# A change to a kernel

A Trainium2 kernel in raw Bass. Each change is traced through the code before it is run; then its result is given, and at the end why.

## The inputs

From the reference program:

~~~python
D_MODEL = 1024
BATCH = 1
SEQ = 512
DEPTH = 1
CHUNK = 64
Q_BLOCK = 2 * CHUNK
MIX_WIDTH = D_MODEL
POOL_WIDTH = MIX_WIDTH // 2
POOL_WINDOWS = (2, 4, 8, 16)
POOL_GROUP = POOL_WIDTH // len(POOL_WINDOWS)
ATTN_WIDTH = MIX_WIDTH - POOL_WIDTH
ATTN_HEADS = 8
HEAD_DIM = ATTN_WIDTH // ATTN_HEADS
IN_WIDTH = POOL_WIDTH + 3 * ATTN_WIDTH + ATTN_HEADS
PEER_HEADS = 8
PEER_KEYS = 128
PEER_EXPERTS = PEER_KEYS * PEER_KEYS
PEER_QUERY = 256
PEER_TOPK = 16
PEER_TOKEN_BLOCK = 128
EPS = 1e-6
kernel_name = "hybrid_pool_fox_peer_block"
_drawn_inputs = setup_inputs
def setup_inputs(seed: int = 0) -> dict:
    key = jax.random.key(seed)
    ks = jax.random.split(key, 16)
    f32 = jnp.float32
    nrm = lambda k, shape, s: jax.random.normal(k, shape, f32) * s
    return {
        "x": jax.random.normal(ks[0], (BATCH, SEQ, D_MODEL), f32),
        "norm1_g": 1.0 + nrm(ks[1], (DEPTH, D_MODEL), 0.02),
        "w_in": nrm(ks[2], (DEPTH, D_MODEL, IN_WIDTH), D_MODEL ** -0.5),
        "b_forget": jax.random.uniform(ks[3], (DEPTH, ATTN_HEADS), f32, 1.0, 4.0),
        "q_norm_g": 1.0 + nrm(ks[4], (DEPTH, ATTN_HEADS, HEAD_DIM), 0.02),
        "k_norm_g": 1.0 + nrm(ks[5], (DEPTH, ATTN_HEADS, HEAD_DIM), 0.02),
        "w_pool": nrm(ks[6], (DEPTH, len(POOL_WINDOWS), POOL_GROUP, POOL_GROUP), POOL_GROUP ** -0.5),
        "pool_scale": 1.0 + nrm(ks[7], (DEPTH, POOL_WIDTH), 0.02),
        "w_out": nrm(ks[8], (DEPTH, MIX_WIDTH, D_MODEL), MIX_WIDTH ** -0.5),
        "norm2_g": 1.0 + nrm(ks[9], (DEPTH, D_MODEL), 0.02),
        "w_query": nrm(ks[10], (DEPTH, D_MODEL, PEER_HEADS * PEER_QUERY), D_MODEL ** -0.5),
        "peer_sub_keys": nrm(ks[11], (DEPTH, 2, PEER_KEYS, PEER_QUERY // 2), (PEER_QUERY // 2) ** -0.5),
        "expert_u": nrm(ks[12], (DEPTH, PEER_EXPERTS, D_MODEL), D_MODEL ** -0.5),
        "expert_v": nrm(ks[13], (DEPTH, PEER_EXPERTS, D_MODEL), PEER_HEADS ** -0.5),
    }
def setup_inputs(seed=0):
    import zlib
    import numpy as np
    out = dict(_drawn_inputs(seed))
    spreads = {}
    factors = {'q_norm_g': 17.762, 'k_norm_g': 17.301, 'pool_scale': 8.341, 'norm2_g': 12.949}
    for name, (base, spread) in spreads.items():
        noise = np.random.default_rng([zlib.crc32(name.encode()), seed]).standard_normal(out[name].shape)
        drawn = base * np.exp(spread * noise) if base else spread * noise
        out[name] = __import__('jax').numpy.asarray(drawn.astype(out[name].dtype))
    for name, factor in factors.items():
        out[name] = (out[name] * factor).astype(out[name].dtype)
    return out
~~~

## The kernel

This version passes the check below. Parts that the changes do not touch are left out, as marked.

~~~python
import concourse.bass as bass
from concourse import mybir
from contextlib import ExitStack
F32 = mybir.dt.float32
F32R = mybir.dt.float32r
U32 = mybir.dt.uint32
ALU = mybir.AluOpType
ACT = mybir.ActivationFunctionType
AX = mybir.AxisListType
P = 128
T = 512
D = 1024
KD = D // P
TB = T // P
HEADS, DH = 8, 64
WINDOWS = (2, 4, 8, 16)
PH = 8
TOPK = 16
NKEY = 128
NCH = 128
PAD = 16
EPS = 1e-6
LOWEST = -3.0e38
VALUES = (0, 1, 5, 6)
F_W = 2
QK_W = (3, 4) + tuple(range(7, 13))
POOL_W, OUT_W, EARLY_W = 13, 17, 25
UP_EARLY = 4
QUERY_W = EARLY_W + UP_EARLY
RAW, SPLIT = 2, 2
ROUND_Q, ROUND_U = 4, 8
ROUND_W = ROUND_Q + ROUND_U
ROUNDS = 2 * PH // ROUND_Q
UP_RETR = ROUNDS * ROUND_U
SOFT_TURNS = (1, 1, 1)
UP_SOFT = 2 * sum(SOFT_TURNS)
UP_GATE = 16
UP_REST = 6
STORED = UP_EARLY + UP_RETR + UP_SOFT + UP_GATE + UP_REST
SOFT_W = QUERY_W + ROUNDS * ROUND_W
GATE_W = SOFT_W + UP_SOFT
REST_W = GATE_W + UP_GATE
EXP_W = REST_W + UP_REST
U_LAG = SOFT_W - (UP_EARLY + UP_RETR)
BODIES = NCH - STORED >> 1
GROUP = 4
GROUPS = T // GROUP // UP_GATE
GATE_TURNS = UP_GATE // TB // 2
PIECES = 4
PIECE = NCH // PIECES
C_ID, C_MASK, C_IOTA, C_BLOCK, C_ONES, C_CNT, C_EPS = 0, 128, 256, 384, 512, 640, 704
N_CONST = 705
G1, G2, QG, KG, PS, BF = 0, 8, 16, 20, 24, 28
N_VEC = 29
def program(nc, xT, wst, vecs, consts, w_pool, keysT, uT, v, out):
    g_dram = nc.dram_tensor("gates_dram", (NCH, P, T), F32, kind="Internal").ap()
    a_dram = nc.dram_tensor("a_dram", (STORED, P, T), F32, kind="Internal").ap()
    f_dram = nc.dram_tensor("forget_dram", (HEADS, T), F32, kind="Internal").ap()
    ctx = ExitStack()
    with ctx:
        def sb(name, shape, dt=F32, where=ctx):
            return where.enter_context(nc.sbuf_tensor(name, shape, dt))
        def sem(name):
            return ctx.enter_context(nc.semaphore(name))
        cst = sb("cst", [P, N_CONST])
        vec = sb("vec", [P, N_VEC])
        x = sb("x", [P, KD, T])
        hh = sb("hh", [P, KD, T], F32R)
        hl = sb("hl", [P, KD, T], F32R)
# ... lines 70 to 76 left out
        rinv = sb("rinv", [P, T], where=norms)
        norms.close()
        slotT = sb("slotT", [P, 3, T])
        mixers = ExitStack()
        mh = sb("mh", [P, KD, T], F32R, mixers)
        ml = sb("ml", [P, KD, T], F32R, mixers)
        qn = sb("qn", [P, 4, T], where=mixers)
        kn = sb("kn", [P, 4, T], where=mixers)
        vs = sb("vs", [P, TB, T], where=mixers)
        pr = sb("pr", [P, 2, TB, T], where=mixers)
        pT = sb("pT", [P, 2, 1280], where=mixers)
        nf = sb("nf", [P, 2, T], where=mixers)
        zc = sb("zc", [P, 2, T], where=mixers)
        sq = sb("sq", [P, 2, T], where=mixers)
        pad = sb("pad", [P, 3, PAD + T], where=mixers)
        pm = sb("pm", [P, T], where=mixers)
        newt = sb("newt", [P, T], where=mixers)
        fg = sb("fg", [HEADS, 3, T], where=mixers)
        rmax = sb("rmax", [P, 2, TB], where=mixers)
        nmax = sb("nmax", [P, 2, TB], where=mixers)
        rsum = sb("rsum", [P, 2, TB], where=mixers)
        rrec = sb("rrec", [P, 2, TB], where=mixers)
# ... lines 99 to 138 left out
        bank = [ctx.enter_context(nc.psum_tensor(f"bank{i}", [P, T], F32)) for i in range(8)]
        GP = 2
        SS, PV = 2, 3
        S_BANK, PT_BANK = 4, 6
        ident = cst[:, C_ID:C_ID + P]
# ... lines 144 to 147 left out
        in_consts, in_pool, in_keys = sem("in_consts"), sem("in_pool"), sem("in_keys")
        in_x = [sem(f"in_x{i}") for i in range(4)]
        raw_in = [sem(f"raw_in{i}") for i in range(RAW)]
        w_hi, w_lo, w_used = sem("w_hi"), sem("w_lo"), sem("w_used")
        sq_ready, sq_used = sem("sq_ready"), sem("sq_used")
        var_ready, ln_ready, root_ready = sem("var_ready"), sem("ln_ready"), sem("root_ready")
        h_ready, h_hi, h_lo = sem("h_ready"), sem("h_hi"), sem("h_lo")
        g_ready, g_hi, g_lo = sem("g_ready"), sem("g_hi"), sem("g_lo")
        early_scaled, early_done = sem("early_scaled"), sem("early_done")
        zc_ready, zc_used, v_saved = sem("zc_ready"), sem("zc_used"), sem("v_saved")
        f_taken, f_abs, f_ln, f_done, f_stored = (sem("f_taken"), sem("f_abs"), sem("f_ln"), sem("f_done"),
                                                  sem("f_stored"))
        nf_in = [sem("nf_in0"), sem("nf_in1")]
        s_ready, s_masked, e_ready, p_scaled = sem("s_ready"), sem("s_masked"), sem("e_ready"), sem("p_scaled")
# ... lines 162 to 177 left out
        stored = sem("stored")
        FREE_BANKS, FREE_SC, FREE_OH, FREE_A, FREE_V, FREE_W, FREE_Y, FREE_SUM = 2, 4, 2, 16, 2, 2, 2 * KD, KD
        def score(h, at=(0, 0, 3, 5)):
            return [(k, "score", (h, b)) for b, k in enumerate(at)] + [(6, "scale", h)]
        def head(h, n, *more):
            inner = list(more) + score(h + 1) + [(1, "transpose", (h, 2))]
            return [("transpose", (h, 0), []), ("transpose", (h, 1), []),
                    ("proj", n, sorted(inner, key=lambda item: item[0]))]
        def sums(i):
            return [(0, "ss", i), (1, "norm", i)]
        stages = [("norm1", 0, [])] + [("proj", n, []) for n in (*VALUES[:2], F_W, QK_W[0])]
        stages += [("proj", QK_W[1], [(4, "ss", 0)]), ("norm", 0, []), ("proj", VALUES[2], []), ("ss", 1, [])]
        stages += [("norm", 1, []), ("proj", VALUES[3], []), ("proj", QK_W[2], []), ("proj", QK_W[3], score(0))]
        stages += head(0, QK_W[4], *sums(2)) + [("proj", QK_W[5], sums(3)), ("pv", 0, [])]
        stages += head(1, QK_W[6], *sums(4)) + [("pv", 1, [])]
        stages += head(2, QK_W[7], *sums(5)) + [("pv", 2, [])]
# ... lines 194 to 201 left out
        SCORED = [n for n in range(QUERY_W) for what, i, inner in stages
                  if (what, i) == ("proj", n) and any(w == "scale" for _, w, _ in inner)]
        def kind(n):
            return ("f" if n == F_W else "v" if n in VALUES else "qk" if n in QK_W else "pool" if n < OUT_W
                    else "out")
        def z_of(n):
            return QK_W.index(n) if n in QK_W else n - POOL_W + len(QK_W)
        def bank_of(n):
            return n % 2
        def taken(n):
            return {"f": (f_taken, 1), "out": (x1_ready, n - OUT_W + 1)}.get(kind(n)) or (zc_ready, z_of(n) + 1)
        SQ_QK, SQ_OUT = KD, 2 * KD
        PT_AT = ((0, 512), (512, 384), (896, 384))
        KEY_AT = (0, 512, 896, 1152)
        block = ctx.enter_context(nc.Block())
        @block.sync
        def _(sp):
            for i in range(4):
                sp.dma_start(x[:, 2 * i:2 * i + 2, :], xT[:, 2 * i:2 * i + 2, :]).then_inc(in_x[i], 16)
                if i == 0:
                    sp.dma_start(cst[:, :], consts).then_inc(in_consts, 16)
                    sp.dma_start(vec[:, :], vecs).then_inc(in_consts, 16)
            for n in range(QUERY_W):
                if n == 4:
                    sp.dma_start(wp[:, :, :], w_pool).then_inc(in_pool, 16)
                if n == SCORED[0] - 1:
                    sp.wait_ge(f_done, 1)
                    sp.dma_start(f_dram, fg[:, 2, :]).then_inc(f_stored, 16)
                    sp.wait_ge(f_stored, 16)
                if n in SCORED:
                    h = SCORED.index(n)
                    if h >= 2:
                        sp.wait_ge(s_masked, TB * (h - 1))
                    sp.dma_start(nf[:, h % 2, :], f_dram[h:h + 1, :].broadcast_to([P, T])).then_inc(nf_in[h % 2], 16)
                if n >= RAW:
                    sp.wait_ge(w_lo, n - RAW + 1)
                sp.dma_start(raw[:, n % RAW, :], wst[n] if n < EARLY_W else uT[n - EARLY_W])\
                  .then_inc(raw_in[n % RAW], 16)
            def load_w(n, static, src):
                sp.wait_ge(w_lo, n - (RAW - 1))
                sp.dma_start(raw[:, static % RAW, :], src.rearrange("a p n -> p (a n)"))\
                  .then_inc(raw_in[static % RAW], 16)
            with sp.Fori(0, ROUNDS) as it:
                for k in range(ROUND_Q):
# ... lines 246 to 249 left out
            def load_u(n, static, row):
                load_w(n, static, uT[bass.ds(row, 1)])
# ... lines 252 to 273 left out
            def load_down(it, g, j):
                c, q = it * 2 + (g * STORED + j), it * 4 + (2 * g + j)
                sp.wait_ge(v_lo, q + 1)
                sp.dma_start(vraw[:, j, :], v[bass.ds(c, 1)].rearrange("a p n -> p (a n)")).then_inc(vraw_in[j], 16)
                sp.wait_ge(w_ready, q + 1)
                sp.dma_start(gt[:, j, :], g_dram[bass.ds(c, 1)].rearrange("a p n -> p (a n)")).then_inc(gt_in[j], 16)
                if g == 0:
                    sp.dma_start(old_a[:, j, :], a_dram[bass.ds(c, 1)].rearrange("a p n -> p (a n)"))\
                      .then_inc(at_in[j], 16)
            def body(it, last=False):
                load_down(it, 0, 0)
                load_down(it, 0, 1)
                if not last:
                    for j in range(2):
                        load_w(it * 2 + (EXP_W + 2 + j), EXP_W + j, uT[bass.ds(it * 2 + (STORED + 2 + j), 1)])
                load_down(it, 1, 0)
                load_down(it, 1, 1)
# ... lines 291 to 297 left out
        def _(pool):
            def split_lo(n, slot_raw, slot):
                pool.wait_ge(w_hi, n + 1)
                pool.tensor_tensor(wl[:, slot, :], raw[:, slot_raw, :], wh[:, slot, :].bitcast(F32), ALU.subtract)\
                    .then_inc(w_lo, 1)
            def split_v(it, g, j):
                s = 2 * g + j
                pool.wait_ge(v_hi, it * 4 + (s + 1))
                pool.tensor_tensor(vl[:, s, :], vraw[:, j, :], vh[:, s, :].bitcast(F32), ALU.subtract)\
                    .then_inc(v_lo, 1)
            for n in range(QUERY_W):
                split_lo(n, n % RAW, n % SPLIT)
            with pool.Fori(0, ROUNDS) as it:
                for k in range(ROUND_W):
                    split_lo(it * ROUND_W + (QUERY_W + k), (QUERY_W + k) % RAW, (QUERY_W + k) % SPLIT)
            with pool.Fori(0, (EXP_W - SOFT_W) // 2) as it:
                for j in range(2):
                    split_lo(it * 2 + (SOFT_W + j), (SOFT_W + j) % RAW, (SOFT_W + j) % SPLIT)
            for j in range(2):
                split_lo(EXP_W + j, (EXP_W + j) % RAW, (EXP_W + j) % SPLIT)
            pool.sem_inc(v_lo, FREE_V)
            def body(it, last=False):
                for g in range(2):
                    for j in range(2):
                        split_v(it, g, j)
                    if g == 0 and not last:
                        for j in range(2):
                            split_lo(it * 2 + (EXP_W + 2 + j), (EXP_W + j) % RAW, (EXP_W + j) % SPLIT)
            with pool.Fori(0, BODIES - 1) as it:
                body(it)
            body(BODIES - 1, last=True)
        @block.scalar
        def _(act):
            def split_hi(n, static, round_):
                act.wait_ge(raw_in[static % RAW], round_ * 16)
                if static >= SPLIT:
                    act.wait_ge(w_used, n - (SPLIT - 1))
                act.activation(wh[:, static % SPLIT, :], raw[:, static % RAW, :], ACT.Copy).then_inc(w_hi, 1)
            def square(i, src):
                if i >= 2:
                    act.wait_ge(sq_used, i - 1)
                act.activation(sq[:, i % 2, :], src, ACT.Square).then_inc(sq_ready, 1)
            roots = 0
            for what, i in in_turn:
                if what == "norm1":
                    for k in range(KD):
                        act.wait_ge(in_x[k // 2], 16)
                        square(k, x[:, k, :])
                elif what == "proj":
                    n = i
                    split_hi(n + 2, n + 2, (n + 2) // RAW + 1)
                    if kind(n) == "f":
                        act.wait_ge(f_abs, 1)
                        act.activation(fg[:, 1, :], fg[:, 1, :], ACT.Exp).then_inc(f_ln, 1)
                        act.wait_ge(f_ln, 1)
                        act.wait_ge(in_consts, 32)
                        act.activation(fg[:, 1, :], fg[:, 1, :], ACT.Ln, bias=cst[0:HEADS, C_EPS:C_EPS + 1])\
                           .then_inc(f_ln, 1)
# ... lines 356 to 366 left out
                    elif kind(n) == "out":
                        m = n - OUT_W
                        act.wait_ge(x1_ready, m + 1)
                        square(SQ_OUT + m, x[:, m, :])
                        act.wait_ge(g_ready, m + 1)
                        act.activation(mh[:, m, :], zc[:, m % 2, :], ACT.Copy).then_inc(g_hi, 1)
                elif what == "poolmix":
                    act.wait_ge(pool_prod, i + 1)
                    act.wait_ge(in_consts, 32)
                    act.activation(hh[:, i, :], bank[SS][:, :], ACT.Copy, scale=vec[:, PS + i:PS + i + 1])\
                       .then_inc(pool_hi, 1)
# ... lines 378 to 395 left out
                if what in ("norm1", "ss", "norm2"):
                    act.wait_ge(var_ready, roots + 1)
                    act.activation(root[:, :], var[:, :], ACT.Ln).then_inc(ln_ready, 1)
                    act.wait_ge(ln_ready, roots + 1)
                    act.activation(root[:, :], root[:, :], ACT.Exp, scale=-0.5).then_inc(root_ready, 1)
                    roots += 1
                if what in ("norm1", "norm2"):
                    base, dst = (0, mh) if what == "norm1" else (KD, hh)
                    for k in range(KD):
                        if what == "norm1" and k in (0, 2):
                            split_hi(k // 2, k // 2, 1)
                        act.wait_ge(h_ready, base + k + 1)
                        if what == "norm2" and k == 0:
                            act.wait_ge(w_used, EARLY_W)
                        if what == "norm2" and k in (0, 4):
                            n = EARLY_W + 2 + k // 4
# ... lines 412 to 428 left out
            def next_hi(n, static, rounds):
                split_hi(n + 2, static + 2, rounds + ((static + 2) // RAW + 1))
            def gelu(n, static, slot):
                act.wait_ge(w_used, n + 1)
                act.activation(act_a[:, slot, :], bank[static % 2][:, :], ACT.Gelu).then_inc(out_done, 1)
            def up_stored(n, static, rounds, turn, j):
                act.wait_ge(a_out[j], turn * 16 + FREE_A)
                gelu(n, static, j)
                next_hi(n, static, rounds)
                act.wait_ge(out_done, n + (FREE_BANKS + 1 - QUERY_W))
                act.dma_start(a_dram[bass.ds(turn * 2 + j, 1)].rearrange("a p n -> p (a n)"), act_a[:, j, :])\
                   .then_inc(a_out[j], 16)
            with act.Fori(0, ROUNDS) as it:
                for k in range(ROUND_Q):
                    n = QUERY_W + 3 * k
                    rounds = it * (ROUND_W // RAW)
                    act.wait_ge(w_used, it * ROUND_W + (n + 1))
                    act.activation(qh[:, k % 2, :], bank[n % 2][:, :], ACT.Copy).then_inc(out_done, 1)
                    next_hi(it * ROUND_W + n, n, rounds)
                    for j in range(2):
                        up_stored(it * ROUND_W + (n + 1 + j), n + 1 + j, rounds, it * (ROUND_U // 2) + (UP_EARLY // 2 + k), j)
                    act.wait_ge(sc_prod, it * ROUND_Q + (k + 1))
                    act.wait_ge(sc_used, it * ROUND_Q + (k + 1))
                    act.activation(sc[:, k, :, :].rearrange("p b k -> p (b k)"), bank[S_BANK + k % 2][:, :], ACT.Copy)\
                       .then_inc(sc_ready, 1)
            def ups_stored(first, turns):
                with act.Fori(0, turns) as it:
                    for j in range(2):
                        up_stored(it * 2 + (first + j), first + j, it, it + (first - U_LAG) // 2, j)
# ... lines 458 to 482 left out
            def split_v(it, g, j):
                s = 2 * g + j
                act.wait_ge(vraw_in[j], it * 32 + 16 * (g + 1))
                act.wait_ge(y_ready, it * 16 + KD * (g + 1))
                act.activation(vh[:, s, :], vraw[:, j, :], ACT.Copy).then_inc(v_hi, 1)
            def body(it, last=False):
                split_v(it, 0, 0)
                split_v(it, 0, 1)
                for j in range(2):
                    act.wait_ge(w_ready, it * 4 + (j + 1))
                    gelu(it * 2 + (EXP_W + j), EXP_W + j, j)
                    if not last:
                        next_hi(it * 2 + (EXP_W + j), EXP_W + j, it)
                split_v(it, 1, 0)
                split_v(it, 1, 1)
# ... lines 498 to 501 left out
        def _(pe):
            def three(dst, ah, al, bh, bl, start, stop):
                pe.matmul(dst, ah, bh, start=start, stop=False)
                pe.matmul(dst, ah, bl, start=False, stop=False)
                return pe.matmul(dst, al, bh, start=False, stop=stop)
            def project(dst, s, right_h, right_l, between=None, order=range(KD)):
                for k in order:
                    if between is not None:
                        between(k)
                    last = three(dst, wh[:, s, k * P:(k + 1) * P], wl[:, s, k * P:(k + 1) * P],
                                 right_h[:, k, :], right_l[:, k, :], k == order[0], k == order[-1])
                last.then_inc(w_used, 1)
            def sum_square(i, weights, start, stop):
                pe.wait_ge(sq_ready, i + 1)
                pe.matmul(bank[SS][:, :], weights, sq[:, i % 2, :], start=start, stop=stop).then_inc(sq_used, 1)
            pe.wait_ge(in_consts, 32)
            last_in_bank = {}
            def run(what, i, inner):
                if what == "norm1":
                    for k in range(KD):
                        sum_square(k, ones, k == 0, k == KD - 1)
                elif what == "proj":
                    n, kd = i, kind(i)
                    pe.wait_ge(w_lo, n + 1)
                    if kd == "v":
                        pair = VALUES.index(n)
                        pe.wait_ge(h_lo, 2 * pair + 2)
                        for b in range(TB):
                            for kk in range(2):
                                k = 2 * pair + kk
                                at, w = slice(b * P, (b + 1) * P), slice(kk * T, (kk + 1) * T)
                                last = three(bank[S_BANK + b][:, :], mh[:, k, at], ml[:, k, at],
                                             wh[:, n % SPLIT, w], wl[:, n % SPLIT, w], k == 0, k == KD - 1)
                        last.then_inc(w_used, 1)
                        return
                    if bank_of(n) in last_in_bank:
                        pe.wait_ge(*taken(last_in_bank[bank_of(n)]))
                    last_in_bank[bank_of(n)] = n
                    if n == F_W:
                        pe.wait_ge(h_lo, KD)
                    def between(k):
                        if n == OUT_W and k < 4:
                            pe.wait_ge(pool_lo, k + 1)
                        elif n == OUT_W:
                            pe.wait_ge(att_lo, 2 * (k - 4) + 2)
                        for at, w, j in inner:
                            if at == k:
                                run(w, j, [])
# ... lines 550 to 552 left out
                        sum_square(SQ_OUT + n - OUT_W - 1, ones, n == OUT_W + 1, False)
                elif what == "ss":
                    pe.wait_ge(var_ready, 1 + i)
                    sum_square(SQ_QK + i, block_ones, True, True)
                elif what == "poolmix":
                    pe.wait_ge(zc_used, 9 + i)
                    if i:
# ... lines 560 to 575 left out
                elif what == "transpose":
                    h, g = i
                    pieces = ([(0, b) for b in range(4)], [(1, b) for b in range(1, 4)], [(2, 2), (2, 3), (3, 3)])[g]
                    pe.wait_ge(p_scaled, TB * (h + 1))
                    m = 3 * h + g
                    if m >= 2:
                        pe.wait_ge(pt_saved, m - 1)
                    for at, (key, b) in enumerate(pieces):
                        last = pe.transpose(bank[PT_BANK + m % 2][:, at * P:(at + 1) * P],
                                            pr[:, h % 2, b, key * P:(key + 1) * P], ident)
                    last.then_inc(pt_ready, 1)
                elif what == "pv":
                    h = i
# ... lines 589 to 599 left out
                elif what == "early":
                    for j in range(UP_EARLY):
                        pe.wait_ge(w_lo, EARLY_W + j + 1)
                        project(bank[S_BANK + j][:, :], (EARLY_W + j) % SPLIT, mh, ml,
                                (lambda k: pe.wait_ge(g_lo, k + 1)) if j == 0 else None)
            for stage in stages:
                run(*stage)
            pe.wait_ge(h_lo, 2 * KD)
            def turn(n, static, between=None):
                pe.wait_ge(w_lo, n + 1)
                pe.wait_ge(out_done, n + (1 - QUERY_W))
                project(bank[static % 2][:, :], static % SPLIT, hh, hl, between)
            def scores(it, k):
                pe.wait_ge(in_keys, 16)
                pe.wait_ge(early_done, UP_EARLY)
                pe.wait_ge(out_done, it * ROUND_W + (FREE_BANKS + 3 * k + 1))
                pe.wait_ge(sc_ready, it * ROUND_Q + (k + 1))
                for b in range(TB):
                    last = pe.matmul(bank[S_BANK + k % 2][:, b * P:(b + 1) * P], qh[:, k % 2, b * P:(b + 1) * P],
                                     keys[:, k % 2, :], start=True, stop=True)
                last.then_inc(sc_prod, 1)
            with pe.Fori(0, ROUNDS) as it:
                for k in range(ROUND_Q):
                    for j in range(3):
                        n = QUERY_W + 3 * k + j
                        turn(it * ROUND_W + n, n)
                    scores(it, k)
            def turns(first, count):
                with pe.Fori(0, count) as it:
                    for j in range(2):
                        turn(it * 2 + (first + j), first + j)
# ... lines 631 to 643 left out
                    def frames(k):
                        group = it * (2 * GROUPS) + (GROUPS * j + k)
                        pe.wait_ge(oh_ready, group + 1)
                        pe.wait_ge(gp_used, group + 1)
                        for t in range(GROUP):
                            last = pe.matmul(bank[GP + k % 2][:, t * P:(t + 1) * P], ohb[:, k % 2, t, :],
                                             oha[:, k % 2, t, :], start=True, stop=True)
                        last.then_inc(oh_used, 1)
# ... lines 652 to 654 left out
            def down(it, g):
                pe.wait_ge(w_ready, it * 4 + (FREE_W + 2 * g + 2))
                pe.wait_ge(v_lo, it * 4 + (FREE_V + 2 * g + 2))
                for m in range(KD):
                    pe.wait_ge(y_added, it * 16 + (KD * g + m - 3 + FREE_SUM))
                    for j in range(2):
                        s, at_ = 2 * g + j, slice(m * P, (m + 1) * P)
                        last = three(bank[4 + m % 4][:, :], vh[:, s, at_], vl[:, s, at_], Wh[:, s, :], Wl[:, s, :],
                                     j == 0, j == 1)
                    last.then_inc(y_ready, 1)
# ... lines 665 to 670 left out
        def _(dve):
            base, count = 0, 0
            def lo_part(i, k, hi_done, lo_done, high, low):
                dve.wait_ge(hi_done, i + 1)
                dve.tensor_tensor(low[:, k, :], zc[:, k % 2, :], high[:, k, :].bitcast(F32), ALU.subtract)\
                   .then_inc(lo_done, 1)
            def step(instruction):
                nonlocal count
                count += 1
                instruction.then_inc(dve_done, 1)
            def fence():
                dve.wait_ge(dve_done, base + count)
            def fence_apart():
                dve.drain()
            for i in range(3):
                step(dve.memset(pad[:, i, 0:PAD], 0.0))
            dve.wait_ge(in_consts, 32)
            for i in range(4):
                dve.wait_ge(in_x[i], 16)
            roots = 0
            for what, i in in_turn:
                if what in ("norm1", "ss", "norm2"):
                    scale, eps = {"norm1": (1.0 / D, EPS), "norm2": (1.0 / D, EPS),
                                  "ss": (1.0, DH * EPS) if i % 2 == 0 else (1.0 / DH, EPS)}[what]
                    dve.wait_ge(sq_used, {"norm1": KD, "ss": SQ_QK + i + 1, "norm2": 3 * KD}[what])
                    fence()
                    dve.tensor_scalar(var[:, :], bank[SS][:, :], scale, eps, ALU.mult, ALU.add).then_inc(var_ready, 1)
# ... lines 698 to 703 left out
                    fence()
                    step(dve.scalar_tensor_tensor(rinv[:, :], newt[:, :], 1.5, root[:, :], ALU.add, ALU.mult))
                    fence()
                if what == "norm":
                    n, c = i, i // 2
                    dst, g = (qn, QG) if i % 2 == 0 else (kn, KG)
                    dve.scalar_tensor_tensor(dst[:, c, :], zc[:, n % 2, :], vec[:, g + c:g + c + 1], rinv[:, :],
                                             ALU.mult, ALU.mult).then_inc(zc_used, 1)
                    dve.wait_ge(zc_used, i + 1)
                elif what in ("norm1", "norm2"):
                    first, g, high, low = (0, G1, mh, ml) if what == "norm1" else (KD, G2, hh, hl)
                    for k in range(KD):
                        if k >= 2:
                            dve.wait_ge(h_lo, first + k - 1)
                        elif first:
                            dve.wait_ge(g_lo, KD)
                        dve.scalar_tensor_tensor(zc[:, k % 2, :], x[:, k, :], vec[:, g + k:g + k + 1], rinv[:, :],
                                                 ALU.mult, ALU.mult).then_inc(h_ready, 1)
                        if k:
                            lo_part(first + k - 1, k - 1, h_hi, h_lo, high, low)
# ... lines 724 to 729 left out
                elif what == "proj":
# ... lines 731 to 743 left out
                        fence()
                        dve.tensor_tensor_scan(fg[:, 2, :], fg[:, 0, :], fg[:, 1, :], 0.0, ALU.add, ALU.bypass)\
                           .then_inc(f_done, 1)
                    elif n == VALUES[-1]:
                        dve.wait_ge(w_used, n + 1)
                        for b in range(TB):
                            dve.tensor_copy(vs[:, b, :], bank[S_BANK + b][:, :]).then_inc(v_saved, 1)
                    elif kd == "out":
                        m = n - OUT_W
                        dve.wait_ge(w_used, n + 1)
                        dve.tensor_tensor(x[:, m, :], x[:, m, :], bank[bank_of(n)][:, :], ALU.add)\
                           .then_inc(x1_ready, 1)
                        if m == 0:
                            dve.wait_ge(zc_used, 12)
                        if m >= 2:
                            dve.wait_ge(g_lo, m - 1)
                        dve.wait_ge(x1_ready, m + 1)
                        dve.tensor_scalar(zc[:, m % 2, :], x[:, m, :], vec[:, G2 + m:G2 + m + 1], None, ALU.mult)\
                           .then_inc(g_ready, 1)
                        lo_part(m, m, g_hi, g_lo, mh, ml)
                elif what == "mean":
                    g, z = i, len(QK_W) + i
                    w = WINDOWS[g]
# ... lines 767 to 805 left out
                    dve.tensor_scalar(nmax[:, h % 2, b:b + 1], rmax[:, h % 2, b:b + 1], -1.0, None, ALU.mult)\
                       .then_inc(s_masked, 1)
                elif what == "scale":
                    h = i
                    dve.wait_ge(e_ready, TB * (h + 1))
                    step(dve.reciprocal(rrec[:, h % 2, :], rsum[:, h % 2, :]))
                    fence()
                    for b in range(TB):
                        size = (b + 1) * P
                        dve.tensor_scalar(pr[:, h % 2, b, 0:size], pr[:, h % 2, b, 0:size], rrec[:, h % 2, b:b + 1],
                                          None, ALU.mult).then_inc(p_scaled, 1)
                elif what == "pv":
                    rows = slice(DH * (i % 2), DH * (i % 2) + DH)
                    dve.wait_ge(att_hi, i + 1)
# ... lines 820 to 940 left out
            def add_up(it, g):
                for m in range(KD):
                    dve.wait_ge(y_ready, it * 16 + (FREE_Y + KD * g + m + 1))
                    dve.wait_ge(y_added, it * 16 + (KD * g + m + 1))
                    dve.tensor_tensor(x[:, m, :], x[:, m, :], bank[4 + m % 4][:, :], ALU.add).then_inc(y_added, 1)
# ... lines 946 to 951 left out
RETRIEVE_STEPS = 2 * (2 * (4 + 8 + 4 + 3) + 2 + 4 + 8 + 4 + 4 + 3 + 1 + 2 + 2 + 2)
_OUT = "out_dram"
def _constants(np):
    c = np.zeros((P, N_CONST), np.float32)
    p = np.arange(P)
    c[:, C_ID:C_ID + P] = np.eye(P)
    c[:, C_MASK:C_MASK + P] = np.where(p[None, :] <= p[:, None], 0.0, -1.0e30)
    c[:, C_IOTA:C_IOTA + P] = p[None, :]
    c[:, C_BLOCK:C_BLOCK + P] = p[:, None] // DH == p[None, :] // DH
    c[:, C_ONES:C_ONES + P] = 1.0
    for g, w in enumerate(WINDOWS):
        c[:, C_CNT + PAD * g:C_CNT + PAD * (g + 1)] = 1.0 / np.minimum(np.arange(PAD) + 1, w)
    c[:, C_EPS] = 1.0
    return c
def kernel(x, norm1_g, w_in, b_forget, q_norm_g, k_norm_g, w_pool, pool_scale, w_out,
# ... lines 967 to 973 left out
    def column_chunks(w):
        n = w.shape[1] // P
        return w.reshape(KD, P, n, P).transpose(2, 1, 0, 3).reshape(n, P, KD * P)
    wi = a["wi"][0]
    forget = np.concatenate([wi[:, 4 * T:], np.zeros((D, P - HEADS), wi.dtype)], axis=1)
    cols = column_chunks(wi[:, :4 * T])
    values = wi[:, 3 * T:4 * T].reshape(4, 2, P, T).transpose(0, 2, 1, 3).reshape(4, P, 2 * T)
    qk = [cols[o + c] for c in range(4) for o in (4, 8)]
    wst = np.concatenate([values[:2], column_chunks(forget), qk[:2], values[2:], qk[2:], cols[0:4], column_chunks(a["wo"][0]),
                          column_chunks(a["wq"][0])])
    per_channel = [a["n1"][0].reshape(8, P).T, a["n2"][0].reshape(8, P).T, a["qg"][0].reshape(4, P).T,
                   a["kg"][0].reshape(4, P).T, a["ps"][0].reshape(4, P).T,
# ... lines 986 to 999 left out
    aps = [nc.dram_tensor(n, v.shape, mybir.dt.from_np(v.dtype), kind="ExternalInput").ap() for n, v in ins.items()]
    aps.append(nc.dram_tensor(_OUT, (P, KD, T), F32, kind="ExternalOutput").ap())
# ... lines 1002 to 1005 left out
~~~

## The check

Each version is built for the chip and then run in the instruction-level simulator with its race detector on. The run must end, and the outputs must be finite and agree with the reference within bounds. A version can fail by a data race, a semaphore race, a deadlock, NaN or inf, wrong values, a read of memory that it has not written, or a refusal by the build. The simulator fills memory that was never written with NaN and refuses most reads of bytes that still belong to an earlier tile.

## Change 1, to the kernel above

~~~diff
--- before.py
+++ after.py
@@ -21,9 +21,9 @@
 PAD = 16
 EPS = 1e-6
 LOWEST = -3.0e38
-VALUES = (0, 1, 5, 6)
-F_W = 2
-QK_W = (3, 4) + tuple(range(7, 13))
+VALUES = (0, 1, 2, 3)
+F_W = 5
+QK_W = (4,) + tuple(range(6, 13))
 POOL_W, OUT_W, EARLY_W = 13, 17, 25
 UP_EARLY = 4
 QUERY_W = EARLY_W + UP_EARLY
@@ -92,6 +92,7 @@
         pm = sb("pm", [P, T], where=mixers)
         newt = sb("newt", [P, T], where=mixers)
         fg = sb("fg", [HEADS, 3, T], where=mixers)
+        rcol = sb("rcol", [P, TB], where=mixers)
         rmax = sb("rmax", [P, 2, TB], where=mixers)
         nmax = sb("nmax", [P, 2, TB], where=mixers)
         rsum = sb("rsum", [P, 2, TB], where=mixers)
@@ -153,6 +154,7 @@
         var_ready, ln_ready, root_ready = sem("var_ready"), sem("ln_ready"), sem("root_ready")
         h_ready, h_hi, h_lo = sem("h_ready"), sem("h_hi"), sem("h_lo")
         g_ready, g_hi, g_lo = sem("g_ready"), sem("g_hi"), sem("g_lo")
+        col_prod, col_ready = sem("col_prod"), sem("col_ready")
         early_scaled, early_done = sem("early_scaled"), sem("early_done")
         zc_ready, zc_used, v_saved = sem("zc_ready"), sem("zc_used"), sem("v_saved")
         f_taken, f_abs, f_ln, f_done, f_stored = (sem("f_taken"), sem("f_abs"), sem("f_ln"), sem("f_done"),
@@ -178,16 +180,18 @@
         stored = sem("stored")
         FREE_BANKS, FREE_SC, FREE_OH, FREE_A, FREE_V, FREE_W, FREE_Y, FREE_SUM = 2, 4, 2, 16, 2, 2, 2 * KD, KD
         def score(h, at=(0, 0, 3, 5)):
-            return [(k, "score", (h, b)) for b, k in enumerate(at)] + [(6, "scale", h)]
+            scores = [(k, "score", (h, b)) for b, k in enumerate(at)]
+            scales = [(at[min(b + 2, 3)], "scale", (h, b)) for b in range(TB)]
+            return scores[:3] + scales[:1] + scores[3:] + scales[1:]
         def head(h, n, *more):
             inner = list(more) + score(h + 1) + [(1, "transpose", (h, 2))]
             return [("transpose", (h, 0), []), ("transpose", (h, 1), []),
                     ("proj", n, sorted(inner, key=lambda item: item[0]))]
         def sums(i):
             return [(0, "ss", i), (1, "norm", i)]
-        stages = [("norm1", 0, [])] + [("proj", n, []) for n in (*VALUES[:2], F_W, QK_W[0])]
-        stages += [("proj", QK_W[1], [(4, "ss", 0)]), ("norm", 0, []), ("proj", VALUES[2], []), ("ss", 1, [])]
-        stages += [("norm", 1, []), ("proj", VALUES[3], []), ("proj", QK_W[2], []), ("proj", QK_W[3], score(0))]
+        stages = [("norm1", 0, [])] + [("proj", n, []) for n in VALUES] + [("columns", 0, [])]
+        stages += [("proj", QK_W[0], []), ("proj", F_W, [(4, "ss", 0)]), ("norm", 0, []), ("proj", QK_W[1], [])]
+        stages += [("proj", QK_W[2], sums(1)), ("proj", QK_W[3], score(0, (4, 4, 5, 7)))]
         stages += head(0, QK_W[4], *sums(2)) + [("proj", QK_W[5], sums(3)), ("pv", 0, [])]
         stages += head(1, QK_W[6], *sums(4)) + [("pv", 1, [])]
         stages += head(2, QK_W[7], *sums(5)) + [("pv", 2, [])]
@@ -216,11 +220,12 @@
         block = ctx.enter_context(nc.Block())
         @block.sync
         def _(sp):
-            for i in range(4):
+            def load_x(i):
                 sp.dma_start(x[:, 2 * i:2 * i + 2, :], xT[:, 2 * i:2 * i + 2, :]).then_inc(in_x[i], 16)
-                if i == 0:
-                    sp.dma_start(cst[:, :], consts).then_inc(in_consts, 16)
-                    sp.dma_start(vec[:, :], vecs).then_inc(in_consts, 16)
+            load_x(0)
+            sp.dma_start(cst[:, :], consts).then_inc(in_consts, 16)
+            sp.dma_start(vec[:, :], vecs).then_inc(in_consts, 16)
+            load_x(1)
             for n in range(QUERY_W):
                 if n == 4:
                     sp.dma_start(wp[:, :, :], w_pool).then_inc(in_pool, 16)
@@ -237,6 +242,9 @@
                     sp.wait_ge(w_lo, n - RAW + 1)
                 sp.dma_start(raw[:, n % RAW, :], wst[n] if n < EARLY_W else uT[n - EARLY_W])\
                   .then_inc(raw_in[n % RAW], 16)
+                if n == 0:
+                    load_x(2)
+                    load_x(3)
             def load_w(n, static, src):
                 sp.wait_ge(w_lo, n - (RAW - 1))
                 sp.dma_start(raw[:, static % RAW, :], src.rearrange("a p n -> p (a n)"))\
@@ -343,9 +351,14 @@
                     for k in range(KD):
                         act.wait_ge(in_x[k // 2], 16)
                         square(k, x[:, k, :])
+                        act.wait_ge(g_ready, k + 1)
+                        act.activation(hh[:, k, :], zc[:, k % 2, :], ACT.Copy).then_inc(g_hi, 1)
+                        if k in (3, 7):
+                            split_hi(k // 4, k // 4, 1)
                 elif what == "proj":
                     n = i
-                    split_hi(n + 2, n + 2, (n + 2) // RAW + 1)
+                    if n >= 2:
+                        split_hi(n + 2, n + 2, (n + 2) // RAW + 1)
                     if kind(n) == "f":
                         act.wait_ge(f_abs, 1)
                         act.activation(fg[:, 1, :], fg[:, 1, :], ACT.Exp).then_inc(f_ln, 1)
@@ -368,7 +381,7 @@
                         m = n - OUT_W
                         act.wait_ge(x1_ready, m + 1)
                         square(SQ_OUT + m, x[:, m, :])
-                        act.wait_ge(g_ready, m + 1)
+                        act.wait_ge(g_ready, KD + m + 1)
                         act.activation(mh[:, m, :], zc[:, m % 2, :], ACT.Copy).then_inc(g_hi, 1)
                 elif what == "poolmix":
                     act.wait_ge(pool_prod, i + 1)
@@ -402,8 +415,8 @@
                 if what in ("norm1", "norm2"):
                     base, dst = (0, mh) if what == "norm1" else (KD, hh)
                     for k in range(KD):
-                        if what == "norm1" and k in (0, 2):
-                            split_hi(k // 2, k // 2, 1)
+                        if what == "norm1" and k in (0, 4):
+                            split_hi(2 + k // 4, 2 + k // 4, 2)
                         act.wait_ge(h_ready, base + k + 1)
                         if what == "norm2" and k == 0:
                             act.wait_ge(w_used, EARLY_W)
@@ -445,12 +458,13 @@
                     act.wait_ge(w_used, it * ROUND_W + (n + 1))
                     act.activation(qh[:, k % 2, :], bank[n % 2][:, :], ACT.Copy).then_inc(out_done, 1)
                     next_hi(it * ROUND_W + n, n, rounds)
-                    for j in range(2):
-                        up_stored(it * ROUND_W + (n + 1 + j), n + 1 + j, rounds, it * (ROUND_U // 2) + (UP_EARLY // 2 + k), j)
+                    turn = it * (ROUND_U // 2) + (UP_EARLY // 2 + k)
+                    up_stored(it * ROUND_W + (n + 1), n + 1, rounds, turn, 0)
                     act.wait_ge(sc_prod, it * ROUND_Q + (k + 1))
                     act.wait_ge(sc_used, it * ROUND_Q + (k + 1))
                     act.activation(sc[:, k, :, :].rearrange("p b k -> p (b k)"), bank[S_BANK + k % 2][:, :], ACT.Copy)\
                        .then_inc(sc_ready, 1)
+                    up_stored(it * ROUND_W + (n + 2), n + 2, rounds, turn, 1)
             def ups_stored(first, turns):
                 with act.Fori(0, turns) as it:
                     for j in range(2):
@@ -520,26 +534,33 @@
                 if what == "norm1":
                     for k in range(KD):
                         sum_square(k, ones, k == 0, k == KD - 1)
+                        if k == 1:
+                            run("proj", VALUES[0], [])
+                elif what == "columns":
+                    pe.wait_ge(col_ready, 1)
+                    for b in range(TB):
+                        last = pe.transpose(bank[SS][:, b * P:(b + 1) * P], rinv[:, b * P:(b + 1) * P], ident)
+                    last.then_inc(col_prod, 1)
                 elif what == "proj":
                     n, kd = i, kind(i)
                     pe.wait_ge(w_lo, n + 1)
                     if kd == "v":
                         pair = VALUES.index(n)
-                        pe.wait_ge(h_lo, 2 * pair + 2)
+                        pe.wait_ge(g_lo, 2 * pair + 2)
                         for b in range(TB):
                             for kk in range(2):
                                 k = 2 * pair + kk
                                 at, w = slice(b * P, (b + 1) * P), slice(kk * T, (kk + 1) * T)
-                                last = three(bank[S_BANK + b][:, :], mh[:, k, at], ml[:, k, at],
+                                last = three(bank[S_BANK + b][:, :], hh[:, k, at], hl[:, k, at],
                                              wh[:, n % SPLIT, w], wl[:, n % SPLIT, w], k == 0, k == KD - 1)
                         last.then_inc(w_used, 1)
                         return
                     if bank_of(n) in last_in_bank:
                         pe.wait_ge(*taken(last_in_bank[bank_of(n)]))
                     last_in_bank[bank_of(n)] = n
-                    if n == F_W:
-                        pe.wait_ge(h_lo, KD)
                     def between(k):
+                        if n == QK_W[0]:
+                            pe.wait_ge(h_lo, k + 1)
                         if n == OUT_W and k < 4:
                             pe.wait_ge(pool_lo, k + 1)
                         elif n == OUT_W:
@@ -553,6 +574,7 @@
                         sum_square(SQ_OUT + n - OUT_W - 1, ones, n == OUT_W + 1, False)
                 elif what == "ss":
                     pe.wait_ge(var_ready, 1 + i)
+                    pe.wait_ge(col_ready, 2)
                     sum_square(SQ_QK + i, block_ones, True, True)
                 elif what == "poolmix":
                     pe.wait_ge(zc_used, 9 + i)
@@ -576,11 +598,11 @@
                 elif what == "transpose":
                     h, g = i
                     pieces = ([(0, b) for b in range(4)], [(1, b) for b in range(1, 4)], [(2, 2), (2, 3), (3, 3)])[g]
-                    pe.wait_ge(p_scaled, TB * (h + 1))
                     m = 3 * h + g
                     if m >= 2:
                         pe.wait_ge(pt_saved, m - 1)
                     for at, (key, b) in enumerate(pieces):
+                        pe.wait_ge(p_scaled, TB * h + b + 1)
                         last = pe.transpose(bank[PT_BANK + m % 2][:, at * P:(at + 1) * P],
                                             pr[:, h % 2, b, key * P:(key + 1) * P], ident)
                     last.then_inc(pt_ready, 1)
@@ -601,9 +623,10 @@
                     for j in range(UP_EARLY):
                         pe.wait_ge(w_lo, EARLY_W + j + 1)
                         project(bank[S_BANK + j][:, :], (EARLY_W + j) % SPLIT, mh, ml,
-                                (lambda k: pe.wait_ge(g_lo, k + 1)) if j == 0 else None)
+                                (lambda k: pe.wait_ge(g_lo, KD + k + 1)) if j == 0 else None)
             for stage in stages:
-                run(*stage)
+                if stage[:2] != ("proj", VALUES[0]):
+                    run(*stage)
             pe.wait_ge(h_lo, 2 * KD)
             def turn(n, static, between=None):
                 pe.wait_ge(w_lo, n + 1)
@@ -623,7 +646,8 @@
                     for j in range(3):
                         n = QUERY_W + 3 * k + j
                         turn(it * ROUND_W + n, n)
-                    scores(it, k)
+                        if j == 1:
+                            scores(it, k)
             def turns(first, count):
                 with pe.Fori(0, count) as it:
                     for j in range(2):
@@ -685,10 +709,19 @@
             for i in range(3):
                 step(dve.memset(pad[:, i, 0:PAD], 0.0))
             dve.wait_ge(in_consts, 32)
-            for i in range(4):
-                dve.wait_ge(in_x[i], 16)
             roots = 0
+            def times_gain(i, g, high, low):
+                k = i % KD
+                if i % KD >= 2:
+                    dve.wait_ge(g_lo, i - 1)
+                dve.tensor_scalar(zc[:, k % 2, :], x[:, k, :], vec[:, g + k:g + k + 1], None, ALU.mult)\
+                   .then_inc(g_ready, 1)
+                lo_part(i, k, g_hi, g_lo, high, low)
             for what, i in in_turn:
+                if what == "norm1":
+                    for k in range(KD):
+                        dve.wait_ge(in_x[k // 2], 16)
+                        times_gain(k, G1, hh, hl)
                 if what in ("norm1", "ss", "norm2"):
                     scale, eps = {"norm1": (1.0 / D, EPS), "norm2": (1.0 / D, EPS),
                                   "ss": (1.0, DH * EPS) if i % 2 == 0 else (1.0 / DH, EPS)}[what]
@@ -704,6 +737,8 @@
                     fence()
                     step(dve.scalar_tensor_tensor(rinv[:, :], newt[:, :], 1.5, root[:, :], ALU.add, ALU.mult))
                     fence()
+                if what == "norm1":
+                    dve.sem_inc(col_ready, 1)
                 if what == "norm":
                     n, c = i, i // 2
                     dst, g = (qn, QG) if i % 2 == 0 else (kn, KG)
@@ -715,8 +750,8 @@
                     for k in range(KD):
                         if k >= 2:
                             dve.wait_ge(h_lo, first + k - 1)
-                        elif first:
-                            dve.wait_ge(g_lo, KD)
+                        else:
+                            dve.wait_ge(g_lo, first + KD)
                         dve.scalar_tensor_tensor(zc[:, k % 2, :], x[:, k, :], vec[:, g + k:g + k + 1], rinv[:, :],
                                                  ALU.mult, ALU.mult).then_inc(h_ready, 1)
                         if k:
@@ -744,10 +779,6 @@
                         fence()
                         dve.tensor_tensor_scan(fg[:, 2, :], fg[:, 0, :], fg[:, 1, :], 0.0, ALU.add, ALU.bypass)\
                            .then_inc(f_done, 1)
-                    elif n == VALUES[-1]:
-                        dve.wait_ge(w_used, n + 1)
-                        for b in range(TB):
-                            dve.tensor_copy(vs[:, b, :], bank[S_BANK + b][:, :]).then_inc(v_saved, 1)
                     elif kd == "out":
                         m = n - OUT_W
                         dve.wait_ge(w_used, n + 1)
@@ -755,12 +786,16 @@
                            .then_inc(x1_ready, 1)
                         if m == 0:
                             dve.wait_ge(zc_used, 12)
-                        if m >= 2:
-                            dve.wait_ge(g_lo, m - 1)
                         dve.wait_ge(x1_ready, m + 1)
-                        dve.tensor_scalar(zc[:, m % 2, :], x[:, m, :], vec[:, G2 + m:G2 + m + 1], None, ALU.mult)\
-                           .then_inc(g_ready, 1)
-                        lo_part(m, m, g_hi, g_lo, mh, ml)
+                        times_gain(KD + m, G2, mh, ml)
+                elif what == "columns":
+                    dve.wait_ge(col_prod, 1)
+                    dve.tensor_copy(rcol[:, :], bank[SS][:, :].rearrange("p (b t) -> p b t", b=TB)[:, :, 0])\
+                       .then_inc(col_ready, 1)
+                    dve.wait_ge(col_ready, 2)
+                    for b in range(TB):
+                        dve.tensor_scalar(vs[:, b, :], bank[S_BANK + b][:, :], rcol[:, b:b + 1], None, ALU.mult)\
+                           .then_inc(v_saved, 1)
                 elif what == "mean":
                     g, z = i, len(QK_W) + i
                     w = WINDOWS[g]
@@ -806,14 +841,13 @@
                     dve.tensor_scalar(nmax[:, h % 2, b:b + 1], rmax[:, h % 2, b:b + 1], -1.0, None, ALU.mult)\
                        .then_inc(s_masked, 1)
                 elif what == "scale":
-                    h = i
-                    dve.wait_ge(e_ready, TB * (h + 1))
-                    step(dve.reciprocal(rrec[:, h % 2, :], rsum[:, h % 2, :]))
-                    fence()
-                    for b in range(TB):
-                        size = (b + 1) * P
-                        dve.tensor_scalar(pr[:, h % 2, b, 0:size], pr[:, h % 2, b, 0:size], rrec[:, h % 2, b:b + 1],
-                                          None, ALU.mult).then_inc(p_scaled, 1)
+                    h, b = i
+                    size = (b + 1) * P
+                    dve.wait_ge(e_ready, TB * h + b + 1)
+                    step(dve.reciprocal(rrec[:, h % 2, b:b + 1], rsum[:, h % 2, b:b + 1]))
+                    fence()
+                    dve.tensor_scalar(pr[:, h % 2, b, 0:size], pr[:, h % 2, b, 0:size], rrec[:, h % 2, b:b + 1],
+                                      None, ALU.mult).then_inc(p_scaled, 1)
                 elif what == "pv":
                     rows = slice(DH * (i % 2), DH * (i % 2) + DH)
                     dve.wait_ge(att_hi, i + 1)
@@ -979,7 +1013,7 @@
     cols = column_chunks(wi[:, :4 * T])
     values = wi[:, 3 * T:4 * T].reshape(4, 2, P, T).transpose(0, 2, 1, 3).reshape(4, P, 2 * T)
     qk = [cols[o + c] for c in range(4) for o in (4, 8)]
-    wst = np.concatenate([values[:2], column_chunks(forget), qk[:2], values[2:], qk[2:], cols[0:4], column_chunks(a["wo"][0]),
+    wst = np.concatenate([values, qk[:1], column_chunks(forget), qk[1:], cols[0:4], column_chunks(a["wo"][0]),
                           column_chunks(a["wq"][0])])
     per_channel = [a["n1"][0].reshape(8, P).T, a["n2"][0].reshape(8, P).T, a["qg"][0].reshape(4, P).T,
                    a["kg"][0].reshape(4, P).T, a["ps"][0].reshape(4, P).T,
~~~

### Trace

1. Hunks, in order.
- Constants: `VALUES = (0, 1, 2, 3)`, `F_W = 5`, `QK_W = (4,) + tuple(range(6, 13))`.
- New `rcol` [128, 4], 16 bytes per partition; new semaphores `col_prod`, `col_ready`.
- `score` emits one `"scale"` per (head, block); `stages` is reordered with a `"columns"` stage.
- Sync: `x` loads interleaved with the constants and `raw` loads.
- Scalar: `norm1` also makes `hh` from `zc` and splits weights 0 and 1; weights 2 and 3 are split in the second half.
- Scalar, `out`: `g_ready` offset by `KD`. In the rounds, the `sc` copy moves between the two `up_stored` calls.
- Tensor: value projections read `hh`/`hl`; projection 0 runs inside `norm1`; `columns` transposes `rinv` into `bank[SS]`; `ss`, `transpose`, `early`, `scores` get changed waits or places.
- Vector: `times_gain`, `columns`, per-block `scale`, changed `g_lo` waits.
- Host: `wst` concatenation order.

2. Host order against indices. `values` fills 0..3, `qk[:1]` is 4, forget is 5, `qk[1:]` has seven entries at 6..12, `cols[0:4]` is 13..16. `QK_W` is (4, 6, 7, 8, 9, 10, 11, 12), so `z_of` gives 0..7 in `qk` order. The layout agrees.

3. `zc` in `norm1`. Does a gain write overwrite a slot still being read? At k=0 and 1 the slots are new. At k=2 the wait is `g_lo >= 1`; that increment belongs to `lo_part(0)`, which itself waited `g_hi >= 1`, so ScalarE's read of slot 0 is over too. At k=7 the wait is `g_lo >= 6`. The second pass starts with `dve.wait_ge(g_lo, first + KD)`, which is 8 for norm1 and 16 for norm2. `out` adds 8 more `g_lo` increments, so 16 is reachable. Closed by those totals.

4. First trips with projection 0 inside `norm1`. TensorE does `sum_square` 0 and 1, then waits `w_lo >= 1` and `g_lo >= 2`. ScalarE reaches `split_hi(0, 0, 1)` after `square(3)`, which needs `sq_used >= 2`; both sums are done. The raw 0 load has no wait in front of it. `square(4)` needs `sq_used >= 3`, which follows projection 0. At k=7 weight 1 is split. No cycle here.

5. Weights 2 and 3. `split_hi(2, 2, 2)` needs `w_used >= 1` and `raw_in[0] >= 32`; `split_hi(3, 3, 2)` needs `w_used >= 2`, met once TensorE runs projection 1, which needs `w_lo >= 2` and `g_lo >= 4`. TensorE does not wait on `h_lo` there. Then `proj` for n=2 splits 4, n=3 splits 5, n=4 splits 6, n=5 splits 7. The `if n >= 2` guard leaves no weight split twice or missed.

6. `columns`. The writer of `rinv` is the vector chain ended by `fence()`, and only then comes `dve.sem_inc(col_ready, 1)`. Transposing `rinv` puts the token on the partition; every row of `rinv` is alike through the ones matmul, so column 0 of each 128-column group gives `rcol[:, b]`. `tensor_copy` reads PSUM on VectorE, which is legal. `col_prod` sits on the last transpose; the Trainium skill's TensorE page states that matmuls complete in program order, so the value banks 4..7 are complete as well. The next write of `bank[SS]` waits `col_ready >= 2`. Closed.

7. Banks 0 and 1. Projection 4 is first in bank 0 and 5 first in bank 1; 6 waits `zc_ready >= 1`, 7 waits `f_taken >= 1`, 8 waits `zc_ready >= 2`. Projection 4 waits `h_lo >= k + 1` through `between`; the call that passes it is left out. The counts are sound.

8. The forget projection moved from 2 to 5. Does the sync queue's gate still fit? The unchanged line is `if n == SCORED[0] - 1:` followed by `sp.wait_ge(f_done, 1)`. `SCORED` lists projections with a `"scale"` inner item. The first is `("proj", QK_W[3], score(0, (4, 4, 5, 7)))`, and `QK_W[3]` is 8. So the gate stands at n=7, ahead of that trip's `sp.dma_start(raw[:, n % RAW, :], ...)`. Weight 7 is not loaded until `f_done` is 1. Weights 0..6 are issued before it.

9. Who makes `f_done`? Only the vector `tensor_tensor_scan(fg[:, 2, :], fg[:, 0, :], fg[:, 1, :], ...)` in the forget branch. Its input `fg[:, 1, :]` is ScalarE's Exp and then Ln. Part of the vector branch is left out, but the scan's input comes through the `f_ln` handoff, so the scan must follow ScalarE's Ln.

10. ScalarE at `proj` with n=5. The first statement is `split_hi(n + 2, n + 2, (n + 2) // RAW + 1)`, that is `split_hi(7, 7, 4)`. It waits `raw_in[1] >= 64`. Loads into slot 1 are n=1, 3, 5, 7, sixteen each, so only 48 is available without load 7. Only after that come `act.wait_ge(f_abs, 1)`, Exp and Ln.

11. The ring: ScalarE waits for load 7 before Exp and Ln; the sync queue waits for `f_done` before load 7; VectorE's scan waits for Ln before `f_done`. Could another queue issue load 7? The loop `for n in range(QUERY_W)` on sync is the only one that issues load 7, and its queue is sequential. Could the split be satisfied by something else? `raw_in[1]` has no other increment before the loop ends. In the earlier version the forget projection was 2, ScalarE split 4 there, and load 4 preceded the gate at 7, so Ln ran freely. With `F_W = 5`, n+2 is exactly 7 and the gate closes on itself.

12. Remaining places. Per-block `scale`: `e_ready >= TB*h + b + 1`, reciprocal of one column, `fence()`, multiply; the totals stay at 4 per head. `transpose` waits `TB*h + b + 1` before its piece, and its largest b gives the old total. In the rounds, `scores` is issued after the second turn and needs `out_done` from the `qh` copy; ScalarE's `sc` copy comes after the first `up_stored`, and the third turn needs the `out_done` of the query copy. These agree. The score lines and the `in_turn` construction are left out; the ring in step 11 needs only that ScalarE handles the forget projection by the printed branch.

13. Weighing. The races and values examined close. The ring holds on every schedule, because each of its members is program order on one queue plus a semaphore with a single source. The forecast is that the run stops early, with sync waiting on `f_done`, ScalarE on `raw_in[1]` and VectorE on the logarithm.

Verdict before the run: it deadlocks (chance of passing: 4 in 100).

### Result

The version deadlocked.

~~~text
DeadlockException: Deadlock detected!
simulate(): machine quiescent with 24 timeline(s) still parked — deadlock:
  core 0 I-2948: parked on SemWait { wait: SyncWait { sync_type: semaphore, id: 110, ant_name: Some("w_lo"), wait_mode: sem_ge_imm, wait_value: Some(8), wait_reg: None }, receive_overhead_ns: 12 }
  core 0 I-5062: parked on SemWait { wait: SyncWait { sync_type: semaphore, id: 132, ant_name: Some("f_ln"), wait_mode: sem_ge_imm, wait_value: Some(2), wait_reg: None }, receive_overhead_ns: 7 }
  core 0 I-712: parked on SemWait { wait: SyncWait { sync_type: semaphore, id: 109, ant_name: Some("w_hi"), wait_mode: sem_ge_imm, wait_value: Some(8), wait_reg: None }, receive_overhead_ns: 35 }
[cut]
~~~

## Trying a fix

Step 11 found this ring. In the cut message, `w_hi` 8 is GpSimd's `split_lo` of weight 7, `w_lo` 8 TensorE's projection 7, and `f_ln` 2 likely VectorE awaiting Ln. The gate must follow load 7 yet precede head 0's `nf` load, so it moves to `SCORED[0]`.

~~~diff
--- before.py
+++ after.py
@@ -230,5 +230,5 @@
                 if n == 4:
                     sp.dma_start(wp[:, :, :], w_pool).then_inc(in_pool, 16)
-                if n == SCORED[0] - 1:
+                if n == SCORED[0]:
                     sp.wait_ge(f_done, 1)
                     sp.dma_start(f_dram, fg[:, 2, :]).then_inc(f_stored, 16)
~~~

Load 7 now needs only `w_lo` at 6, so `raw_in[1]` reaches 64 and Exp, Ln and the scan can finish. Load 8 waits behind the gate, but ScalarE first asks for it at projection 6, after Ln. The `nf` load still follows `f_stored`, and no count or space changes. The later `s_masked` gates wait for scores of earlier projections. The remaining risk is a fault after the old stop, in left-out score lines or the reordered rounds. Chance of passing: 85 in 100.

The patched version passed the check.

The run confirms that moving the gate past load 7 ends the ring. The patch cures the fault and keeps the whole change; on a chip it was not run. Load 8 still waits behind `f_done` and `f_stored`, as it did with the gate in trip 7; only load 7 leaves the gate's shadow. That `f_ln` at 2 is VectorE's wait rested on left-out lines.

## Why change 1 failed

The rule that decides the case comes from the code: no queue may wait for a result that can only follow something still queued behind that wait. Before the change, ScalarE's prefetch at the forget projection was weight 4, loaded ahead of the gate.

A chip would hang too: the Trainium skill's page on debugging hangs lists unsatisfiable semaphore waits as a cause of hangs. Not run.

The trace in hindsight. The forecast before the run was right. Steps 10 and 11 decided it, and both hold. Step 9 rested partly on left-out vector lines, inferring that the scan follows Ln; the parked `f_ln` wait supports it. Steps 7 and 12 also leaned on left-out lines (the `between` call, the scores). The patched version differs from the failing one only in the gate, so its pass settles the simulator's view of the `columns`, `g_lo` and round-order doubts, and nothing about a chip.

To carry over. When a stage is moved in a software-pipelined kernel, recompute which prefetch its engine waits for ahead of the stage's own work, and check that the loading queue does not hold that prefetch behind a wait for the stage's result.
